# A change to a kernel

A Trainium2 kernel in Tile for eight cores. Each change is traced through the code before it is run; then its result is given, and at the end why.

## The inputs

From the reference program:

~~~python
D_MODEL = 1024
BATCH = 1
SEQ = 1024
DEPTH = 1
SSM_D_INNER = D_MODEL
SSM_HEAD_DIM = 64
SSM_HEADS = SSM_D_INNER // SSM_HEAD_DIM
SSM_GROUPS = 4
SSM_STATE = 128
SSM_CONV = 4
SSM_CHUNK = 128
SSM_CONV_DIM = SSM_D_INNER + 2 * SSM_GROUPS * SSM_STATE
ATT_D = D_MODEL
ATT_HEAD_DIM = 64
ATT_HEADS = ATT_D // ATT_HEAD_DIM
ATT_BLOCK = 128
RMS_EPS = 1e-6
IN_SPLITS = (SSM_D_INNER, SSM_CONV_DIM, SSM_HEADS, ATT_D, ATT_D, ATT_D, ATT_HEADS, ATT_D, D_MODEL, D_MODEL)
IN_COLS = SSM_D_INNER + SSM_CONV_DIM + SSM_HEADS + 4 * ATT_D + ATT_HEADS + 2 * D_MODEL
kernel_name = 'hybrid_ssd_fox_gated_merge'
_drawn_inputs = setup_float32
def setup_float32(seed: int = 0) -> dict:
    key = jax.random.key(0)
    ks = jax.random.split(key, 16)
    f32 = jnp.float32
    nl = DEPTH
    nrm = jax.random.normal
    x = nrm(ks[0], (BATCH, SEQ, D_MODEL), f32)
    pre_norm_g = 1.0 + 0.05 * nrm(ks[1], (nl, D_MODEL), f32)
    w_in = nrm(ks[2], (nl, D_MODEL, IN_COLS), f32) * D_MODEL ** -0.5
    conv_w = nrm(ks[3], (nl, SSM_CONV, SSM_CONV_DIM), f32) * SSM_CONV ** -0.5
    conv_b = 0.02 * nrm(ks[4], (nl, SSM_CONV_DIM), f32)
    dt0 = jnp.exp(jax.random.uniform(ks[5], (nl, SSM_HEADS), f32, minval=math.log(1e-3), maxval=math.log(1e-1)))
    dt_bias = dt0 + jnp.log(-jnp.expm1(-dt0))
    a_log = jnp.log(jax.random.uniform(ks[6], (nl, SSM_HEADS), f32, minval=1.0, maxval=16.0))
    d_skip = 1.0 + 0.1 * nrm(ks[7], (nl, SSM_HEADS), f32)
    ssm_norm_g = 1.0 + 0.05 * nrm(ks[8], (nl, SSM_D_INNER), f32)
    fgate_b = jax.random.uniform(ks[9], (nl, ATT_HEADS), f32, minval=1.0, maxval=4.0)
    w_branch_ssm = nrm(ks[10], (nl, SSM_D_INNER, D_MODEL), f32) * SSM_D_INNER ** -0.5
    w_branch_att = nrm(ks[11], (nl, ATT_D, D_MODEL), f32) * ATT_D ** -0.5
    w_out = nrm(ks[12], (nl, D_MODEL, D_MODEL), f32) * D_MODEL ** -0.5
    post_norm_g = 1.0 + 0.05 * nrm(ks[13], (nl, D_MODEL), f32)
    return {'x': x, 'pre_norm_g': pre_norm_g, 'w_in': w_in, 'conv_w': conv_w, 'conv_b': conv_b,
            'dt_bias': dt_bias, 'a_log': a_log, 'd_skip': d_skip, 'ssm_norm_g': ssm_norm_g,
            'fgate_b': fgate_b, 'w_branch_ssm': w_branch_ssm, 'w_branch_att': w_branch_att,
            'w_out': w_out, 'post_norm_g': post_norm_g}
def setup_float32(seed=0):
    import zlib
    import numpy as np
    out = dict(_drawn_inputs(seed))
    spreads = {}
    factors = {'conv_b': 2.977}
    for name, (base, spread) in spreads.items():
        noise = np.random.default_rng([zlib.crc32(name.encode()), seed]).standard_normal(out[name].shape)
        drawn = base * np.exp(spread * noise) if base else spread * noise
        out[name] = __import__('jax').numpy.asarray(drawn.astype(out[name].dtype))
    for name, factor in factors.items():
        out[name] = (out[name] * factor).astype(out[name].dtype)
    return out
def setup_inputs():
    return {k: jnp.asarray(v).astype(jnp.bfloat16) for k, v in setup_float32(0).items()}
~~~

## The kernel

This version passes the check below.

~~~python
import concourse.bass as bass
import concourse.tile as tile
from concourse import mybir
F32 = mybir.dt.float32
BF = mybir.dt.bfloat16
ACT = mybir.ActivationFunctionType
ALU = mybir.AluOpType
AX = mybir.AxisListType
T = 1024
KT = 8
EPS = 1e-6
O_Z, O_XS, O_B, O_C, O_DT = 0, 1024, 2048, 2560, 3072
O_Q, O_K, O_V, O_F, O_ZA, O_GS, O_GA = 3088, 4112, 5136, 6160, 6176, 7200, 8224
def input_shard_spec():
    c8 = ("core_a", "core_b", "hbm")
    return {
        "dt_bias": (None, c8),
        "a_log": (None, c8),
        "d_skip": (None, c8),
        "fgate_b": (None, c8),
    }
def kernel(tc: tile.TileContext, ins: dict, outs: list) -> None:
    nc = tc.nc
    x, w_in, out = ins["x"], ins["w_in"], outs[0]
    pid = nc.partition_id()
    grp = pid // 2
    groups = [list(range(8))]
    with (
        tc.sbuf_pool(name="sb", bufs=1) as sb,
        tc.psum_pool(name="ps", bufs=1) as ps,
    ):
        _n = [0]
        def S(shape, dt=BF, tag=None, bufs=1):
            _n[0] += 1
            return sb.tile(shape, dt, name=f"t{_n[0]}", tag=tag or f"t{_n[0]}", bufs=bufs)
        def P1(shape=(128, 512), dt=F32):
            _n[0] += 1
            return ps.tile(list(shape), dt, name=f"p{_n[0]}", tag="b1", bufs=2)
        def PM(shape=(128, 512), dt=F32):
            _n[0] += 1
            return ps.tile(list(shape), dt, name=f"p{_n[0]}", tag="mm", bufs=2)
        def P2(shape=(128, 1024), dt=F32):
            _n[0] += 1
            return ps.tile(list(shape), dt, name=f"p{_n[0]}", tag="b2", bufs=2)
        x2 = x[0]
        win = w_in[0]
        def load_cols(eng, off, n, idx, width=None, tag=None):
            t = S([128, KT, width or n], tag=tag)
            eng.dma_start(
                out=t[:, :, 0:n],
                in_=win[:, bass.ds(idx * n + off, n)].rearrange("(k p) c -> p k c", p=128),
            )
            return t
        xb = [S([128, 1024], BF, tag=f"pk{b}", bufs=2) for b in range(8)]
        for b in range(8):
            (nc.sync if b % 2 == 0 else nc.scalar).dma_start(out=xb[b][:], in_=x2[b * 128:(b + 1) * 128, :])
        ident = S([128, 128])
        nc.vector.memset(ident[:], 0.0)
        nc.gpsimd.affine_select(out=ident[:], in_=ident[:], compare_op=ALU.not_equal, fill=1.0, base=0, pattern=[[-1, 128]], channel_multiplier=1)
        pre_g = S([128, KT], F32)
        nc.gpsimd.dma_start(out=pre_g[:], in_=ins["pre_norm_g"][0].rearrange("(k p) -> p k", p=128))
        wv = load_cols(nc.sync, O_V, 128, pid, width=132)
        nc.gpsimd.dma_start(out=wv[:, :, 128:130], in_=win[:, bass.ds(pid * 2 + O_DT, 2)].rearrange("(k p) c -> p k c", p=128))
        nc.gpsimd.dma_start(out=wv[:, :, 130:132], in_=win[:, bass.ds(pid * 2 + O_F, 2)].rearrange("(k p) c -> p k c", p=128))
        hp = S([128, 6], F32)
        for i, nm_ in enumerate(("dt_bias", "fgate_b", "a_log")):
            nc.gpsimd.dma_start(out=hp[:, 2 * i:2 * i + 2], in_=ins[nm_][0:1, :].to_broadcast([128, 2]))
        w_q = load_cols(nc.sync, O_Q, 128, pid, tag="w_q")
        w_k = load_cols(nc.sync, O_K, 128, pid, tag="w_k")
        sm16 = S([128, 16])
        for i, (off, idx) in enumerate([(0, pid), (1024, grp), (1536, grp)]):
            nc.sync.dma_start(out=sm16[:, i * 4:i * 4 + 4], in_=ins["conv_w"][0][:, bass.ds(idx * 128 + off, 128)].rearrange("j c -> c j"))
            nc.sync.dma_start(out=sm16[:, 12 + i:13 + i], in_=ins["conv_b"][0][bass.ds(idx * 128 + off, 128)].unsqueeze(1))
        for h in range(2):
            nc.sync.dma_start(out=sm16[h * 64:(h + 1) * 64, 15:16], in_=ins["d_skip"][0:1, h:h + 1].to_broadcast([64, 1]))
        w_xs = load_cols(nc.sync, O_XS, 128, pid, tag="w_xs")
        w_B = load_cols(nc.sync, O_B, 128, grp, tag="w_B")
        w_C = load_cols(nc.sync, O_C, 128, grp, tag="w_C")
        w_z = load_cols(nc.sync, O_Z, 128, pid, tag="w_z")
        w_za = load_cols(nc.sync, O_ZA, 128, pid, tag="w_za")
        tri = S([128, 128])
        nc.vector.memset(tri[:], 0.0)
        nc.gpsimd.affine_select(out=tri[:], in_=tri[:], compare_op=ALU.is_gt, fill=1.0, base=0, pattern=[[-1, 128]], channel_multiplier=1)
        mask_qk = S([128, 128])
        nc.vector.memset(mask_qk[:], 0.0)
        nc.gpsimd.affine_select(out=mask_qk[:], in_=mask_qk[:], compare_op=ALU.is_ge, fill=-1e30, base=0, pattern=[[-1, 128]], channel_multiplier=1)
        mask_kq = S([128, 128])
        nc.vector.memset(mask_kq[:], 0.0)
        nc.gpsimd.affine_select(out=mask_kq[:], in_=mask_kq[:], compare_op=ALU.is_ge, fill=-1e30, base=0, pattern=[[1, 128]], channel_multiplier=-1)
        sng = S([128, KT], F32)
        nc.gpsimd.dma_start(out=sng[:], in_=ins["ssm_norm_g"][0].rearrange("(k p) -> p k", p=128))
        pg_b = S([128, 1024])
        nc.sync.dma_start(out=pg_b[:], in_=ins["post_norm_g"][0:1, :].to_broadcast([128, 1024]))
        w_g = S([128, KT, 2048])
        for k in range(0, KT, 2):
            nc.sync.dma_start(out=w_g[:, k:k + 2, :], in_=win[k * 128:(k + 2) * 128, O_GS:O_GS + 2048].rearrange("(k p) c -> p k c", p=128))
        w_bs = S([128, KT, 1024])
        w_ba = S([128, KT, 1024])
        for t, nm_ in ((w_bs, "w_branch_ssm"), (w_ba, "w_branch_att")):
            for k in range(0, KT, 4):
                nc.sync.dma_start(out=t[:, k:k + 4, :], in_=ins[nm_][0][k * 128:(k + 4) * 128, :].rearrange("(k p) c -> p k c", p=128))
        x_own = S([128, 1024])
        nc.sync.dma_start(out=x_own[:], in_=x2[bass.ds(pid * 128, 128), :])
        nhalf = S([128, 8], F32)
        nc.vector.memset(nhalf[:], -0.5)
        warm = S([128, 1], F32)
        nc.vector.memset(warm[:], 0.0)
        nc.scalar.activation(warm[:], warm[:], ACT.Exp)
        trif = S([128, 128], F32)
        nc.vector.tensor_copy(trif[:], tri[:])
        onesf = S([128, 128], F32)
        nc.vector.memset(onesf[:], 1.0)
        ones = S([128, 128])
        nc.vector.memset(ones[:], 1.0)
        vx = S([128, 8, 2, 65])
        nc.vector.memset(vx[:, :, :, 64], 1.0)
        lfp = S([128, 8, 2], F32)
        nc.vector.memset(lfp[:, 0, :], 0.0)
        QA = [S([128, T]) for _ in range(2)]
        KA = [S([128, T]) for _ in range(2)]
        for h in range(2):
            nc.vector.memset(QA[h][64:97, :], 0.0)
            nc.vector.memset(KA[h][64:97, :], 0.0)
            nc.vector.memset(QA[h][64:67, :], 1.0)
            nc.vector.memset(KA[h][96:97, :], 1.0)
        raws = [S([128, 3 + T]) for _ in range(3)]
        for r_ in raws:
            nc.vector.memset(r_[:, 0:3], 0.0)
        ys_r = S([128, 8, 128])
        ya_r = S([128, 8, 128])
        hT = S([128, KT, T], tag="hT")
        ssx = S([128, 8], F32)
        rsx = S([128, 8], F32)
        junk_a = S([128, 1024], tag="junk")
        junk_v = S([128, 1024], tag="yt")
        for b in range(8):
            if b % 2 == 0:
                nc.scalar.activation(junk_a[:], xb[b][:], ACT.Square, accum_out=ssx[:, b:b + 1])
            else:
                nc.vector.scalar_tensor_tensor(out=junk_v[:], in0=xb[b][:], scalar=1.0, in1=xb[b][:], op0=ALU.mult, op1=ALU.mult, accum_out=ssx[:, b:b + 1])
                sl = slice(b - 1, b + 1)
                nc.vector.tensor_scalar(out=rsx[:, sl], in0=ssx[:, sl], scalar1=1024.0 * EPS, scalar2=None, op0=ALU.add)
                nc.gpsimd.tensor_tensor(out=rsx[:, sl], in0=rsx[:, sl], in1=nhalf[:, 0:2], op=ALU.pow)
                for bb in (b - 1, b):
                    nc.vector.tensor_scalar(out=xb[bb][:], in0=xb[bb][:], scalar1=rsx[:, bb:bb + 1], scalar2=32.0, op0=ALU.mult, op1=ALU.mult)
        def transposes(half):
            for k in range(KT):
                pt = (P1 if k % 2 else PM)((128, 512), BF)
                for j in range(4):
                    nc.tensor.transpose(pt[:, j * 128:(j + 1) * 128], xb[half * 4 + j][:, k * 128:(k + 1) * 128], ident[:])
                dst = hT[:, k, half * 512:(half + 1) * 512]
                if k % 2 == 0:
                    nc.scalar.activation(dst, pt[:], ACT.Copy, scale=pre_g[:, k:k + 1])
                else:
                    nc.vector.tensor_scalar(out=dst, in0=pt[:], scalar1=pre_g[:, k:k + 1], scalar2=None, op0=ALU.mult)
        def proj(w, half):
            p = PM()
            for k in range(KT):
                nc.tensor.matmul(p[:], lhsT=w[:, k, :], rhs=hT[:, k, half * 512:(half + 1) * 512], start=(k == 0), stop=(k == KT - 1))
            return p
        u = S([128, 8, 4], F32)
        for half in range(2):
            transposes(half)
            for b in range(half * 4, half * 4 + 4):
                pv = PM()
                for k in range(KT):
                    nc.tensor.matmul(pv[:, 0:132], lhsT=hT[:, k, b * 128:(b + 1) * 128], rhs=wv[:, k, :], start=(k == 0), stop=(k == KT - 1))
                nc.vector.tensor_tensor(out=u[:, b, :], in0=pv[:, 128:132], in1=hp[:, 0:4], op=ALU.add)
                nc.scalar.copy(vx[:, b, :, 0:64], pv[:, 0:128].rearrange("p (h d) -> p h d", h=2))
            sl = slice(half * 512, (half + 1) * 512)
            p = proj(w_q, half)
            nc.scalar.activation(QA[0][0:64, sl], p[0:64, :], ACT.Copy, scale=0.125)
            nc.vector.tensor_scalar(out=QA[1][0:64, sl], in0=p[64:128, :], scalar1=0.125, scalar2=None, op0=ALU.mult)
            p = proj(w_k, half)
            nc.scalar.copy(KA[0][0:64, sl], p[0:64, :])
            nc.vector.tensor_copy(KA[1][0:64, sl], p[64:128, :])
        ua = S([128, 32], F32)
        uf = u[:].rearrange("p b c -> p (b c)")
        nc.scalar.activation(ua[:], uf, ACT.Abs)
        nc.scalar.activation(ua[:], ua[:], ACT.Exp, scale=-1.0)
        nc.scalar.activation(ua[:], ua[:], ACT.Ln, bias=1.0)
        aexp = S([128, 2], F32)
        nc.scalar.activation(aexp[:], hp[:, 4:6], ACT.Exp)
        ua3 = ua[:].rearrange("p (b c) -> p b c", c=4)
        dt = S([128, 8, 2], F32)
        lf = S([128, 8, 2], F32)
        nc.vector.scalar_tensor_tensor(out=lf[:], in0=u[:, :, 2:4], scalar=0.0, in1=ua3[:, :, 2:4], op0=ALU.min, op1=ALU.subtract)
        for b in range(1, 8):
            nc.vector.tensor_tensor(out=lfp[:, b, :], in0=lfp[:, b - 1, :], in1=lf[:, b - 1, :], op=ALU.add)
        nc.vector.scalar_tensor_tensor(out=dt[:], in0=u[:, :, 0:2], scalar=0.0, in1=ua3[:, :, 0:2], op0=ALU.max, op1=ALU.add)
        da = S([128, 8, 2], F32)
        for h in range(2):
            nc.vector.tensor_scalar(out=da[:, :, h], in0=dt[:, :, h], scalar1=aexp[:, h:h + 1], scalar2=-1.0, op0=ALU.mult, op1=ALU.mult)
        def split(src, n, parts):
            res, cur = [], src
            for i in range(parts):
                hi = S([128, n])
                nc.vector.tensor_copy(hi[:], cur)
                res.append(hi)
                if i + 1 < parts:
                    nxt = S([128, n], F32)
                    nc.vector.tensor_tensor(out=nxt[:], in0=cur, in1=hi[:], op=ALU.subtract)
                    cur = nxt[:]
            return res
        pf = P1()
        nc.tensor.matmul(pf[:, 0:16], lhsT=trif[:], rhs=lf[:].rearrange("p b h -> p (b h)"), start=True, stop=False)
        nc.tensor.matmul(pf[:, 0:16], lhsT=onesf[:], rhs=lfp[:].rearrange("p b h -> p (b h)"), start=False, stop=True)
        nf = S([128, 16], F32)
        nc.vector.tensor_scalar(out=nf[:], in0=pf[:, 0:16], scalar1=-1.0, scalar2=None, op0=ALU.mult)
        n3 = split(nf[:], 16, 3)
        nfs = S([128, 2, 8, 3])
        for i in range(3):
            nc.vector.tensor_copy(nfs[:, :, :, i], n3[i][:].rearrange("p (b h) -> p h b", h=2))
        for h in range(2):
            pr = P2()
            for b in range(8):
                nc.tensor.matmul(pr[64:67, b * 128:(b + 1) * 128], lhsT=nfs[:, h, b, :], rhs=ident[:], start=True, stop=True)
            nc.scalar.copy(KA[h][64:67, :], pr[64:67, :])
        sm = S([128, 16], F32)
        nc.vector.tensor_copy(sm[:], sm16[:])
        dg = S([128, 12, 128])
        for i in range(3):
            for j in range(4):
                nc.vector.tensor_scalar(out=dg[:, i * 4 + j, :], in0=ident[:], scalar1=sm[:, i * 4 + j:i * 4 + j + 1], scalar2=None, op0=ALU.mult)
        daf = da[:].rearrange("p b h -> p (b h)")
        dtf = dt[:].rearrange("p b h -> p (b h)")
        d2 = split(daf, 16, 2)
        pcs = P1()
        for i in range(2):
            nc.tensor.matmul(pcs[:, 0:16], lhsT=tri[:], rhs=d2[i][:], start=(i == 0), stop=(i == 1))
        cs = S([128, 16], F32)
        nc.vector.tensor_copy(cs[:], pcs[:, 0:16])
        seg = S([128, 2, T], F32, tag="seg")
        ecs = S([128, 2, T])
        te = S([128, 16], F32)
        dec = S([128, 16], F32)
        for h in range(2):
            for half in range(2):
                pb = P1()
                for c4 in range(4):
                    c = half * 4 + c4
                    for i in range(2):
                        nc.tensor.matmul(pb[:, c4 * 128:(c4 + 1) * 128], lhsT=d2[i][:, c * 2 + h:c * 2 + h + 1].to_broadcast([128, 128]), rhs=tri[:], start=(i == 0), stop=(i == 1))
                nc.scalar.activation(ecs[:, h, half * 512:(half + 1) * 512], pb[:], ACT.Exp)
                for c4 in range(4):
                    c = half * 4 + c4
                    j = c * 2 + h
                    nc.vector.tensor_scalar(out=seg[:, h, c * 128:(c + 1) * 128], in0=pb[:, c4 * 128:(c4 + 1) * 128], scalar1=cs[:, j:j + 1], scalar2=0.0, op0=ALU.subtract, op1=ALU.min)
                ends = pb[:].rearrange("p (c l) -> p c l", l=128)[:, :, 127]
                cs_v = cs[:].rearrange("p (c h) -> p h c", h=2)[:, h, half * 4:(half + 1) * 4]
                nc.vector.tensor_tensor(out=te[:].rearrange("p (c h) -> p h c", h=2)[:, h, half * 4:(half + 1) * 4], in0=ends, in1=cs_v, op=ALU.subtract)
                nc.vector.tensor_copy(dec[:].rearrange("p (c h) -> p h c", h=2)[:, h, half * 4:(half + 1) * 4], ends)
        nc.scalar.activation(te[:], te[:], ACT.Exp)
        nc.scalar.activation(dec[:], dec[:], ACT.Exp)
        decay = S([128, 2, T], tag="dcy")
        for h in range(2):
            nc.scalar.activation(decay[:, h, :], seg[:, h, :], ACT.Exp)
        w2 = S([128, 16], F32)
        nc.vector.tensor_tensor(out=w2[:], in0=te[:], in1=dtf, op=ALU.mult)
        szT = S([128, T])
        szaT = S([128, T])
        nm = [S([128, 8]) for _ in range(2)]
        def maxpass(h, qb):
            p = P2()
            w = (qb + 1) * 128
            for c0 in range(0, w, 512):
                c1 = min(w, c0 + 512)
                last = c1 == w
                nc.tensor.matmul(p[:, c0:c1], lhsT=QA[h][0:67, qb * 128:(qb + 1) * 128], rhs=KA[h][0:67, c0:c1], start=True, stop=not last)
                if last:
                    nc.tensor.matmul(p[:, qb * 128:w], lhsT=ident[:], rhs=mask_qk[:], start=False, stop=True)
            nc.vector.tensor_reduce(out=nm[h][:, qb:qb + 1], in_=p[:, 0:w], op=ALU.max, axis=AX.X, negate=True)
        conv = [S([128, T]) for _ in range(3)]
        for i, w in enumerate((w_xs, w_B, w_C)):
            for half in range(2):
                p = proj(w, half)
                nc.scalar.copy(raws[i][:, 3 + half * 512:3 + (half + 1) * 512], p[:])
                if i * 2 + half < 4:
                    maxpass(0, i * 4 + half * 2)
                    maxpass(0, i * 4 + half * 2 + 1)
            for half in range(2):
                pc = P1()
                for j in range(4):
                    nc.tensor.matmul(pc[:], lhsT=dg[:, i * 4 + j, :], rhs=raws[i][:, j + half * 512:j + half * 512 + 512], start=(j == 0), stop=(j == 3))
                nc.scalar.activation(conv[i][:, half * 512:(half + 1) * 512], pc[:], ACT.Silu, bias=sm[:, 12 + i:13 + i])
        xsT, BT, CT = conv
        def maxrow(h):
            pm = P2()
            for b in range(8):
                nc.tensor.matmul(pm[96:97, b * 128:(b + 1) * 128], lhsT=nm[h][:, b:b + 1], rhs=ident[:], start=True, stop=True)
            nc.vector.tensor_copy(QA[h][96:97, :], pm[96:97, :])
        ptx = P1((128, 1024), BF)
        for c in range(8):
            nc.tensor.transpose(ptx[:, c * 128:(c + 1) * 128], xsT[:, c * 128:(c + 1) * 128], ident[:])
        xdt = S([128, 16, 64], tag="w_xs")
        xde = S([128, 16, 64], tag="w_B")
        px3 = ptx[:].rearrange("p (c f) -> p c f", f=64)
        nc.vector.tensor_tensor(out=xde[:], in0=px3, in1=w2[:].unsqueeze(2).to_broadcast([128, 16, 64]), op=ALU.mult)
        nc.vector.tensor_tensor(out=xdt[:], in0=px3, in1=dtf.unsqueeze(2).to_broadcast([128, 16, 64]), op=ALU.mult)
        ptb = P1((128, 1024), BF)
        for c in range(8):
            nc.tensor.transpose(ptb[:, c * 128:(c + 1) * 128], BT[:, c * 128:(c + 1) * 128], ident[:])
        Bt = S([128, 1024], tag="w_C")
        nc.scalar.copy(Bt[:], ptb[:])
        G, CE = decay, ecs
        cbm = S([128, T], tag="w_q")
        for half in range(2):
            pcb = P1()
            for c4 in range(4):
                c = half * 4 + c4
                nc.tensor.matmul(pcb[:, c4 * 128:(c4 + 1) * 128], lhsT=BT[:, c * 128:(c + 1) * 128], rhs=CT[:, c * 128:(c + 1) * 128], start=True, stop=True)
            nc.vector.tensor_tensor(out=cbm[:, half * 512:(half + 1) * 512].rearrange("p (c l) -> p c l", l=128), in0=pcb[:].rearrange("p (c l) -> p c l", l=128), in1=tri[:].unsqueeze(1).to_broadcast([128, 4, 128]), op=ALU.mult)
        nc.gpsimd.tensor_tensor(out=CE[:, 1, :], in0=CT[:], in1=ecs[:, 1, :], op=ALU.mult)
        nc.vector.tensor_tensor(out=CE[:, 0, :], in0=CT[:], in1=ecs[:, 0, :], op=ALU.mult)
        psts = [P1(), P1()]
        for c in range(8):
            nc.tensor.matmul(psts[c // 4][:, (c % 4) * 128:(c % 4 + 1) * 128], lhsT=Bt[:, c * 128:(c + 1) * 128], rhs=xde[:, 2 * c:2 * c + 2, :].rearrange("p a b -> p (a b)"), start=True, stop=True)
        prevf = S([128, 8, 128], F32, tag="tg")
        prevb = S([128, 8, 128], tag="w_k")
        nc.vector.tensor_copy(prevf[:, 1, :], psts[0][:, 0:128])
        for c in range(2, 8):
            for h in range(2):
                hs = slice(h * 64, (h + 1) * 64)
                j = (c - 1) * 2 + h
                nc.vector.scalar_tensor_tensor(out=prevf[:, c, hs], in0=prevf[:, c - 1, hs], scalar=dec[:, j:j + 1], in1=psts[(c - 1) // 4][:, (c - 1) % 4 * 128 + h * 64:(c - 1) % 4 * 128 + (h + 1) * 64], op0=ALU.mult, op1=ALU.add)
        nc.vector.tensor_copy(prevb[:, 1:8, :], prevf[:, 1:8, :])
        for h in range(2):
            nc.vector.tensor_tensor(out=G[:, h, :], in0=cbm[:], in1=decay[:, h, :], op=ALU.mult)
        for w, o in ((w_z, szT), (w_za, szaT)):
            for half in range(2):
                p = proj(w, half)
                nc.scalar.activation(o[:, half * 512:(half + 1) * 512], p[:], ACT.Silu)
        yT = S([128, T], tag="w_z")
        for half in range(2):
            py = P1()
            for h in range(2):
                hs = slice(h * 64, (h + 1) * 64)
                for c4 in range(4):
                    c = half * 4 + c4
                    o = py[hs, c4 * 128:(c4 + 1) * 128]
                    nc.tensor.matmul(o, lhsT=xdt[:, 2 * c + h, :], rhs=G[:, h, c * 128:(c + 1) * 128], start=True, stop=(c == 0))
                    if c > 0:
                        nc.tensor.matmul(o, lhsT=prevb[:, c, hs], rhs=CE[:, h, c * 128:(c + 1) * 128], start=False, stop=True)
            sl = slice(half * 512, (half + 1) * 512)
            yt = S([128, 512], tag="yt")
            nc.vector.scalar_tensor_tensor(out=yt[:], in0=xsT[:, sl], scalar=sm[:, 15:16], in1=py[:], op0=ALU.mult, op1=ALU.add)
            nc.vector.tensor_tensor(out=yT[:, sl], in0=yt[:], in1=szT[:, sl], op=ALU.mult)
        with tc.collective(replica_groups=groups, shared_outs=[ys_r[:], ya_r[:]], sems=2) as cc:
            cc.remote_dma_broadcast_einops(ys_r[:], yT[:], remote_sem=cc.sems[0], rearrange="R p (S t) -> S p R t")
            cc.wait_inc(cc.sems[0], 16, acquire=[ys_r[:]])
            maxrow(0)
            for qb in range(8):
                maxpass(1, qb)
            maxrow(1)
            yaT = S([128, T], tag="w_za")
            oa = S([128, 8, 128])
            for h in range(2):
                Pk = []
                po = None
                for kb in range(9):
                    if kb < 8:
                        p = P2()
                        k0 = kb * 128
                        for c0 in range(0, T, 512):
                            a, c1 = max(k0, c0), c0 + 512
                            if a >= c1:
                                continue
                            first = a == k0
                            nc.tensor.matmul(p[:, a:c1], lhsT=KA[h][0:97, k0:k0 + 128], rhs=QA[h][0:97, a:c1], start=True, stop=not first)
                            if first:
                                nc.tensor.matmul(p[:, k0:k0 + 128], lhsT=ident[:], rhs=mask_kq[:], start=False, stop=True)
                        e = S([128, T], BF, tag=f"pk{kb}", bufs=2)
                        nc.scalar.activation(e[:, k0:T], p[:, k0:T], ACT.Exp)
                        Pk.append(e)
                    qb = kb - 1
                    if qb < 0:
                        continue
                    if qb % 4 == 0:
                        po = P1((128, 4, 65))
                    for j in range(qb + 1):
                        nc.tensor.matmul(po[:, qb % 4, :], lhsT=Pk[j][:, qb * 128:(qb + 1) * 128], rhs=vx[:, j, h, :], start=(j == 0), stop=(j == qb))
                    if qb % 4 == 3:
                        rec = S([128, 4], F32, tag="rec", bufs=2)
                        nc.vector.reciprocal(rec[:], po[:, :, 64])
                        nc.vector.tensor_tensor(out=oa[:, qb - 3:qb + 1, h * 64:(h + 1) * 64], in0=po[:, :, 0:64], in1=rec[:].unsqueeze(2).to_broadcast([128, 4, 64]), op=ALU.mult)
                        if h == 1:
                            sl = slice((qb - 3) * 128, (qb + 1) * 128)
                            pt = P1((128, 512), BF)
                            for j in range(4):
                                nc.tensor.transpose(pt[:, j * 128:(j + 1) * 128], oa[:, qb - 3 + j, :], ident[:])
                            nc.vector.tensor_tensor(out=yaT[:, sl], in0=pt[:], in1=szaT[:, sl], op=ALU.mult)
            cc.remote_dma_broadcast_einops(ya_r[:], yaT[:], remote_sem=cc.sems[1], rearrange="R p (S t) -> S p R t")
            cc.wait_inc(cc.sems[1], 16, acquire=[ya_r[:]])
            w_o = []
            for k in range(KT):
                w_o.append(S([128, 1024], BF, tag=f"pk{k}", bufs=2))
                nc.sync.dma_start(out=w_o[k][:], in_=ins["w_out"][0][k * 128:(k + 1) * 128, :])
            sq = S([128, 8, 128], tag="w_B")
            nc.vector.tensor_tensor(out=sq[:], in0=ys_r[:], in1=ys_r[:], op=ALU.mult)
            pss = PM()
            for g in range(4):
                for i in range(2):
                    nc.tensor.matmul(pss[:, g:g + 1], lhsT=sq[:, 2 * g + i, :], rhs=ones[:, 0:1], start=(i == 0), stop=(i == 1))
            rg4 = S([128, 4], F32)
            nc.vector.tensor_scalar(out=rg4[:], in0=pss[:, 0:4], scalar1=1.0 / 256, scalar2=EPS, op0=ALU.mult, op1=ALU.add)
            nc.gpsimd.tensor_tensor(out=rg4[:], in0=rg4[:], in1=nhalf[:, 0:4], op=ALU.pow)
            rdg = S([128, 4, 128], tag="yt")
            for g in range(4):
                nc.vector.tensor_scalar(out=rdg[:, g, :], in0=ident[:], scalar1=rg4[:, g:g + 1], scalar2=None, op0=ALU.mult)
            rg = PM()
            for g in range(4):
                nc.tensor.matmul(rg[:, g * 128:(g + 1) * 128], lhsT=ones[:], rhs=rdg[:, g, :], start=True, stop=True)
            yn = S([128, 8, 128], tag="w_C")
            for r in range(8):
                nc.vector.scalar_tensor_tensor(out=yn[:, r, :], in0=ys_r[:, r, :], scalar=sng[:, r:r + 1], in1=rg[:, (r // 2) * 128:(r // 2 + 1) * 128], op0=ALU.mult, op1=ALU.mult)
            hown = S([128, KT, 128], tag="w_xs")
            nc.vector.tensor_copy(hown[:], hT[:, :, bass.ds(pid * 128, 128)])
            tg = S([128, 16, 128], tag="tg")
            for q in range(4):
                p = PM()
                for j in range(4):
                    m = q * 4 + j
                    for k in range(KT):
                        nc.tensor.matmul(p[:, j * 128:(j + 1) * 128], lhsT=w_g[:, k, m * 128:(m + 1) * 128], rhs=hown[:, k, :], start=(k == 0), stop=(k == KT - 1))
                nc.scalar.activation(tg[:, q * 4:(q + 1) * 4, :], p[:].rearrange("p (a b) -> p a b", b=128), ACT.Tanh, scale=0.5)
        ms = S([128, 8, 128], tag="w_q")
        mT = S([128, 8, 128], tag="w_k")
        for bi, (wb, yr) in enumerate(((w_bs, yn), (w_ba, ya_r))):
            for half in range(2):
                p = PM()
                for j in range(4):
                    m = half * 4 + j
                    for k in range(KT):
                        nc.tensor.matmul(p[:, j * 128:(j + 1) * 128], lhsT=wb[:, k, m * 128:(m + 1) * 128], rhs=yr[:, k, :], start=(k == 0), stop=(k == KT - 1))
                sl = slice(half * 4, (half + 1) * 4)
                p3 = p[:].rearrange("p (a b) -> p a b", b=128)
                dst = ms if bi == 0 else mT
                nc.vector.scalar_tensor_tensor(out=dst[:, sl, :], in0=tg[:, bi * 8 + half * 4:bi * 8 + half * 4 + 4, :], scalar=1.0, in1=p3, op0=ALU.add, op1=ALU.mult)
                if bi == 1:
                    nc.vector.tensor_tensor(out=mT[:, sl, :], in0=mT[:, sl, :], in1=ms[:, sl, :], op=ALU.add)
        po2 = []
        ss2 = S([128, 2], F32)
        for half in range(2):
            p = P1()
            for k in range(KT):
                nc.tensor.matmul(p[:], lhsT=mT[:, k, :], rhs=w_o[k][:, half * 512:(half + 1) * 512], start=(k == 0), stop=(k == KT - 1))
            nc.scalar.activation(junk_a[:, half * 512:(half + 1) * 512], p[:], ACT.Square, accum_out=ss2[:, half:half + 1])
            po2.append(p)
        nc.vector.tensor_scalar(out=pg_b[:], in0=pg_b[:], scalar1=32.0, scalar2=None, op0=ALU.mult)
        rs = S([128, 1], F32)
        nc.vector.scalar_tensor_tensor(out=rs[:], in0=ss2[:, 0:1], scalar=4096.0 * EPS, in1=ss2[:, 1:2], op0=ALU.add, op1=ALU.add)
        nc.gpsimd.tensor_tensor(out=rs[:], in0=rs[:], in1=nhalf[:, 0:1], op=ALU.pow)
        of = S([128, 1024], tag="of")
        for half in range(2):
            sl = slice(half * 512, (half + 1) * 512)
            t = S([128, 512], BF, tag="rc")
            nc.vector.scalar_tensor_tensor(out=t[:], in0=po2[half][:], scalar=rs[:, 0:1], in1=pg_b[:, sl], op0=ALU.mult, op1=ALU.mult)
            nc.vector.tensor_tensor(out=of[:, sl], in0=t[:], in1=x_own[:, sl], op=ALU.add)
        o_r = S([128, 8, 1024], tag="hT")
        with tc.collective(replica_groups=groups, shared_outs=[o_r[:]], sems=1) as cc:
            cc.remote_dma_broadcast_einops(o_r[:], of[:], remote_sem=cc.sems[0], repeat="R p f -> S p R f")
            cc.wait_inc(cc.sems[0], 16, acquire=[o_r[:]])
        nc.sync.dma_start(out=out[0].rearrange("(r p) f -> p r f", p=128), in_=o_r[:])
~~~

## The check

Each version is built for the chip and then run in the instruction-level simulator with its race detector on. The run must end, and the outputs must be finite and agree with the reference within bounds. A version can fail by a data race, a semaphore race, a deadlock, NaN or inf, wrong values, a read of memory that it has not written, or a refusal by the build. The simulator fills memory that was never written with NaN and refuses most reads of bytes that still belong to an earlier tile. Tile gives a tile its slot at its first write; tiles of one tag take their slots in the order in which the code first writes them, while other ready work may be reordered; a deadlock over slots is found when the kernel is built. The race detector takes semaphore waits and drains, with what follows from them, as order. Queue order serves between TensorE's matmuls and transposes, except in the row-tile case below; on another engine it does not order a compute instruction's write after an earlier compute instruction's read, whatever the distance. It also counts as data races, when nothing orders them, two engines on one PSUM bank and 32-partition quadrant, reads included; two matmuls from different row tiles of one tiling mode into one bank and quadrant; and two Pool instructions in which different Q7 cores both read or both write the same 16 partitions, the cores being counted from each operand's start partition. A wait on an engine's compute instruction covers its earlier compute instructions. Most reads of SBUF or PSUM bytes last written under another tensor's name are refused, padding included.

## Change 1, to the kernel above

~~~diff
--- before.py
+++ after.py
@@ -1,6 +1,8 @@
 import concourse.bass as bass
 import concourse.tile as tile
 from concourse import mybir
+from concourse.libnrt import PhysicalAddress
+from concourse.replica_groups import get_dma_mask_from_physical, logical_to_physical_core_id
 F32 = mybir.dt.float32
 BF = mybir.dt.bfloat16
 ACT = mybir.ActivationFunctionType
@@ -94,7 +96,7 @@
         w_g = S([128, KT, 2048])
         for k in range(0, KT, 2):
             nc.sync.dma_start(out=w_g[:, k:k + 2, :], in_=win[k * 128:(k + 2) * 128, O_GS:O_GS + 2048].rearrange("(k p) c -> p k c", p=128))
-        w_bs = S([128, KT, 1024])
+        w_bs = S([128, KT, 1024], tag="w_bs")
         w_ba = S([128, KT, 1024])
         for t, nm_ in ((w_bs, "w_branch_ssm"), (w_ba, "w_branch_att")):
             for k in range(0, KT, 4):
@@ -450,14 +452,27 @@
         rs = S([128, 1], F32)
         nc.vector.scalar_tensor_tensor(out=rs[:], in0=ss2[:, 0:1], scalar=4096.0 * EPS, in1=ss2[:, 1:2], op0=ALU.add, op1=ALU.add)
         nc.gpsimd.tensor_tensor(out=rs[:], in0=rs[:], in1=nhalf[:, 0:1], op=ALU.pow)
-        of = S([128, 1024], tag="of")
-        for half in range(2):
-            sl = slice(half * 512, (half + 1) * 512)
-            t = S([128, 512], BF, tag="rc")
-            nc.vector.scalar_tensor_tensor(out=t[:], in0=po2[half][:], scalar=rs[:, 0:1], in1=pg_b[:, sl], op0=ALU.mult, op1=ALU.mult)
-            nc.vector.tensor_tensor(out=of[:, sl], in0=t[:], in1=x_own[:, sl], op=ALU.add)
-        o_r = S([128, 8, 1024], tag="hT")
-        with tc.collective(replica_groups=groups, shared_outs=[o_r[:]], sems=1) as cc:
-            cc.remote_dma_broadcast_einops(o_r[:], of[:], remote_sem=cc.sems[0], repeat="R p f -> S p R f")
-            cc.wait_inc(cc.sems[0], 16, acquire=[o_r[:]])
-        nc.sync.dma_start(out=out[0].rearrange("(r p) f -> p r f", p=128), in_=o_r[:])
+        of = [S([128, 512], tag=f"of{half}") for half in range(2)]
+        o_r = [S([128, 8, 512], tag=tag) for tag in ("hT", "w_bs")]
+        with tc.collective(replica_groups=groups, shared_outs=[o_r[0][:], o_r[1][:]], sems=2) as cc:
+            for half in range(2):
+                sl = slice(half * 512, (half + 1) * 512)
+                t = S([128, 512], BF, tag="rc")
+                nc.vector.scalar_tensor_tensor(out=t[:], in0=po2[half][:], scalar=rs[:, 0:1], in1=pg_b[:, sl], op0=ALU.mult, op1=ALU.mult)
+                nc.vector.tensor_tensor(out=of[half][:], in0=t[:], in1=x_own[:, sl], op=ALU.add)
+            o2 = out[0].rearrange("(r p) f -> p r f", p=128)
+            for arm in tc.SwitchCoreId([mybir.EngineType.Pool, mybir.EngineType.SP]):
+                rank = arm.logical % 8
+                phys = logical_to_physical_core_id(arm.logical - rank, arm.node_id_4)
+                dst = PhysicalAddress.from_phys(phys, node_id=arm.node_id_4)
+                mask = get_dma_mask_from_physical(arm.pa.phys, phys)
+                for half in range(2):
+                    cc.remote_dma(o_r[half][:, rank, :], of[half][:], remote_sem=cc.sems[half], pid=dst.pnc, routing_id=dst.rid, dma_engine_mask=mask)
+                if rank == 0:
+                    arrivals = sum(
+                        bin(get_dma_mask_from_physical(logical_to_physical_core_id(arm.logical + r, arm.node_id_4), phys)).count("1")
+                        for r in range(8)
+                    )
+                    for half in range(2):
+                        cc.wait_inc(cc.sems[half], arrivals, acquire=[o_r[half][:]])
+                        nc.sync.dma_start(out=o2[:, :, half * 512:(half + 1) * 512], in_=o_r[half][:])
~~~

### Trace

1. The diff, hunk by hunk.
 - Imports: `PhysicalAddress`, `get_dma_mask_from_physical` and `logical_to_physical_core_id`, all builder names.
 - `w_bs` gets the explicit tag `"w_bs"`, shape [128, 8, 1024] BF, bufs=1.
 - `of` becomes two tiles [128, 512], tags `of0` and `of1`. `o_r` becomes two tiles [128, 8, 512], on tags `hT` and `w_bs`.
 - The last collective now has two shared outputs and two semaphores, and it encloses the final arithmetic.
 - The broadcast to all cores becomes a per-core `SwitchCoreId` with two `remote_dma` calls to one destination. Only the `rank == 0` arm waits and stores `out`.

2. Tags and sizes. `w_bs` is 8*1024*2 = 16384 bytes per partition. The second tile of that tag is 8*512*2 = 8192 bytes, so the slot stays at 16384. `hT` is 8*1024*2 = 16384 bytes, and its new tenant also needs 8192. Before, `of` took 2048 bytes; now `of0` and `of1` take 1024 each. The SBUF sum is unchanged, so space closes.

3. Does the second tenant of `w_bs` arrive while the weights are still read? The weights are read by `lhsT=wb[:, k, m * 128:(m + 1) * 128]` in the `bi == 0` trips, for halves 0 and 1. Those matmuls feed `ms`, which the `bi == 1` trips add into `mT`. `mT` feeds `po2`, which feeds `ss2`, `rs` and then `of`. No later line names `w_bs`. `o_r[1]` comes into use at the collective, after the last reader in code order, so the release needs nothing later than itself. No slot cycle forms.

4. The same for `hT`. Its last reader is `nc.vector.tensor_copy(hown[:], hT[:, :, bass.ds(pid * 128, 128)])` inside the first collective. That first collective is closed before the tail. The slot is free for `o_r[0]` on the local core.

5. Is the destination slot also free on the remote core when a write lands? This matters on rank 0, where seven other cores write into its `hT` and `w_bs` slots. Both tiles are named in `shared_outs=[o_r[0][:], o_r[1][:]]`. The language describes ready signals of a collective that peers wait for, and its outputs are declared there. A sender therefore has the ready signal of rank 0 to wait for, covering both declared tiles. The exact instructions of the signal are not printed.

6. Arithmetic in the collective. Half 0: `t` (tag `rc`) is written from `po2[0]`, then read into `of[0]`. Half 1: a new `t` in the single `rc` slot waits for the half-0 add on the same engine. `po2[0]` and `po2[1]` are the two `b1` slots, and no later `P1()` exists. `po2` is read by VectorE and by the ScalarE Square; `rs` depends on both `ss2` columns, so the VectorE reads follow the ScalarE reads by data. There is no bank conflict. Each `scalar_tensor_tensor` has one PSUM tensor input, which the Trainium skill allows; the second input `pg_b` is in SBUF.

7. The operands of the add: `t[:]`, `x_own[:, sl]` and `of[half][:]` are all [128, 512], starting at partition 0. The two SBUF inputs start in one quadrant. Each `of` byte is written once before any send reads it.

8. The switch, by hand, with eight cores. Arm logical 0: rank 0, base 0, `phys` is the physical id of logical core 0. Arm 3: rank 3, base 3 - 3 = 0, same destination. Arm 7: rank 7, base 0. All eight send into `o_r[half][:, rank, :]`, a [128, 512] slice with row offset rank*512 elements. The source is [128, 512]. Ranks 0 to 7 cover the whole tile with no overlap. Rank 0 also sends to itself, so row 0 is written under the same name. No gap remains for a stale read.

9. Semaphore counts. A sender in arm s uses mask(phys(s), phys(0)) for each of two sends, on `cc.sems[0]` and `cc.sems[1]`. Rank 0 computes `arrivals` as the sum over r of the bit count of mask(phys(0 + r), phys(0)), with the same argument order. So the sum equals the engines used per half, provided each masked engine posts one increment. The Trainium skill says each participating engine's last descriptor posts +1 after that engine's data. The old wait of 16 for eight broadcast sources means two per source; the new count is derived from the masks and need not equal 16. What the mask function returns is not printed, but sender and waiter call it alike.

10. Can increments of the other half satisfy a wait? Half 0 uses semaphore 0 and half 1 uses semaphore 1. Each wait takes the full total of its semaphore. The Trainium skill warns that a partial value tells nothing about which bytes have landed when DMAs share a semaphore; here all contributors are summed, so the wait can pass only after all eight. This closes.

11. Could rank 0 wait before its own send? In its arm both `remote_dma` calls stand before the `if rank == 0` waits. Other arms hold no wait on a receipt, so no core depends on rank 0 beyond readiness. Readiness on rank 0 depends on its own local readers of step 3 and 4. No circular wait follows. Senders' arms contain Pool and SP work only, which matches the engines named in `SwitchCoreId`; `nc.sync.dma_start` is on SP.

12. The store. `o2[:, :, half * 512:(half + 1) * 512]` is [128, 8, 512] over `(r p) f -> p r f`, source [128, 8, 512]. Row r*128+p gets rank r's partition p, columns by half. The core with pid r computed tokens r*128 onward through `hown` and `x_own`. The two stores write disjoint columns. `acquire=[o_r[half][:]]` places each store after its wait.

13. What of the output on cores 1 to 7? Earlier every core stored the full `out`; now only the core with rank 0 does. If the check reads each core's own `out`, seven stay unwritten. The kernel declares only an input sharding, and the printed check does not say which core's output is compared. The lines do not decide this, so it stays the main doubt. Values on rank 0 are complete.

14. Unread tiles on cores 1 to 7: `o_r` there is never read, since the store and the wait are both within the rank 0 arm. Unfilled bytes meet no reader. The semaphores there receive no increments, because every destination is rank 0.

15. Weighing. The riskiest access is the store of `o_r[1]` on rank 0 from the former `w_bs` slot; `cc.wait_inc(cc.sems[half], arrivals, acquire=[o_r[half][:]])` closes it, with arrivals counted from the senders' own masks. Remaining doubts are the unwritten outputs of the seven other cores and unprinted builder rules for a switch within a collective. The forecast is a pass, with moderate confidence.

Verdict before the run: it passes the check (chance of passing: 69 in 100).

### Result

The version passed the check.

## Why change 1 passed

A near version read memory that it had not written, or went out of bounds:

~~~text
concourse.bass_interp.WorkerFailure: Worker process crashed during simulation: 2 (exit code 1), 3 (exit code 1), 6 (exit code 1), 8 (exit code 1)
Worker 2 raised RuntimeError: Attempt to read data for sbuf tensor t246_1539 (id: 139) accessed memory that's potentially conflicting with
- t46_228 (line 37, id: 51)
(The other workers' errors are in this exception's `raised`, and on stderr.)
~~~

From that version to this one:

~~~diff
--- before.py
+++ after.py
@@ -461,5 +461,6 @@
                 nc.vector.scalar_tensor_tensor(out=t[:], in0=po2[half][:], scalar=rs[:, 0:1], in1=pg_b[:, sl], op0=ALU.mult, op1=ALU.mult)
                 nc.vector.tensor_tensor(out=of[half][:], in0=t[:], in1=x_own[:, sl], op=ALU.add)
-            for arm in tc.SwitchCoreId([mybir.EngineType.Pool]):
+            o2 = out[0].rearrange("(r p) f -> p r f", p=128)
+            for arm in tc.SwitchCoreId([mybir.EngineType.Pool, mybir.EngineType.SP]):
                 rank = arm.logical % 8
                 phys = logical_to_physical_core_id(arm.logical - rank, arm.node_id_4)
@@ -475,5 +476,3 @@
                     for half in range(2):
                         cc.wait_inc(cc.sems[half], arrivals, acquire=[o_r[half][:]])
-        o2 = out[0].rearrange("(r p) f -> p r f", p=128)
-        for half in range(2):
-            (nc.sync if half == 0 else nc.scalar).dma_start(out=o2[:, :, half * 512:(half + 1) * 512], in_=o_r[half][:])
+                        nc.sync.dma_start(out=o2[:, :, half * 512:(half + 1) * 512], in_=o_r[half][:])
~~~

The easiest place to break is the read of `o_r` on cores that receive nothing. Every `cc.remote_dma(o_r[half][:, rank, :], ...)` targets the core of rank 0, so on the seven others `o_r[0]` and `o_r[1]` are never written. Their slots, on tags `hT` and `w_bs`, still hold the earlier tiles' bytes.

The line that keeps this right is `nc.sync.dma_start(out=o2[:, :, half * 512:(half + 1) * 512], in_=o_r[half][:])` standing inside `if rank == 0:`. Only the core that gets all eight slices reads them.

In the near version the two stores stood after the switch, so every core ran them. Its message names a read of sbuf tensor `t246_1539` conflicting with `t46_228`; counted through the calls that raise `_n[0]`, tile 246 is `o_r[0]` and tile 46 is `hT`, the earlier tenant of its slot. Rules from the check: most reads of bytes that still belong to an earlier tile are refused.

On rank 0, `cc.wait_inc(cc.sems[half], arrivals, acquire=[o_r[half][:]])` executes nothing itself (settled fact); it makes that core's later store wait for the count. `arrivals` sums the mask bits of all eight senders, and each half has its own semaphore. `mybir.EngineType.SP` joined the switch's list together with the `nc.sync` store; no run shows the store without it.

On a chip. No chip run of this version is shown, and a pass in the simulator leaves that open.

The trace in hindsight. Step 14 decided it: `o_r` is unread on the other cores because the store is in the rank 0 arm. Its last sentence, "The semaphores there receive no increments", is false: no send reaches them, but the join of the switch pads the arms that announce less up to the largest count. Step 12 closed the store on rank 0.

Step 11 is partly false: its "before the `if rank == 0` waits" treats `cc.wait_inc` as a wait that runs; by default it executes nothing and this core's later store waits.

Steps 5 and 9 rested on unprinted lines: the ready signals and the mask function. The result settles step 13's doubt: unwritten `out` on seven cores did not fail this check. It also settles the switch inside a collective.

To carry over. When a broadcast becomes a send to one core, check that every read of a receive buffer that the other cores do not write themselves, final stores included, runs only on the core that receives, since elsewhere the slot still holds its earlier tile's bytes or bytes that were never written.
